# A change to a kernel

A Trainium2 kernel in Tile. Each change is traced through the code before it is run; then its result is given, and at the end why.

## The inputs

From the reference program:

~~~python
D_MODEL = 1024
BATCH = 1
SEQ = 512
DEPTH = 4
N_MIXERS = 3
EPS = 1e-6
N_GLA = (DEPTH + 2) // 3
N_SGU = (DEPTH + 1) // 3
N_FOX = DEPTH // 3
GLA_HEADS = 4
GLA_DK = D_MODEL // (2 * GLA_HEADS)
GLA_DV = D_MODEL // GLA_HEADS
GLA_KD = GLA_HEADS * GLA_DK
GLA_VD = GLA_HEADS * GLA_DV
GLA_RANK = 16
GLA_NORMALIZER = 16.0
GLA_CHUNK = 64
GLA_IN = 2 * GLA_KD + 2 * GLA_VD + GLA_RANK
SGU_WIDTH = D_MODEL
SGU_GROUPS = 4
SGU_GDIM = SGU_WIDTH // SGU_GROUPS
SGU_CHUNK = 128
SGU_IN = 3 * SGU_WIDTH
FOX_HEADS = 16
FOX_DH = 64
FOX_AD = FOX_HEADS * FOX_DH
FOX_BLOCK = 128
FOX_IN = 4 * FOX_AD + FOX_HEADS
FORGET_BIAS_INIT = 2.0
DEPTH_2 = 2
GRID_W = 64
CTX_LEN = 256
NORM_EPS = 1e-6
ROPE_THETA = 10000.0
Q_BLOCK = 128
GDN_HEADS = 8
GDN_DK = 64
GDN_DV = 64
GDN_CONV = 5
GDN_CHUNK = 64
GDN_QK_W = GDN_HEADS * GDN_DK
GDN_V_W = GDN_HEADS * GDN_DV
MLA_HEADS = 8
MLA_NOPE = 64
MLA_ROPE = 32
MLA_V = 64
MLA_Q_LORA = 256
MLA_KV_LORA = 128
NA_HEADS = 8
NA_DIM = 64
NA_WIN_H = 8
def setup_inputs(seed=0):
    out = dict(first_inputs(seed))
    for name, value in second_inputs(seed + 1).items():
        if name != "x":
            out[name + "_2"] = value
    return out
def setup_inputs(seed=0):
    import zlib
    import numpy as np
    out = dict(_drawn_inputs(seed))
    spreads = {}
    factors = {'fox_b_f': 3.976,
     'fox_g_q': 2.76,
     'fox_g_k': 2.874,
     'b_mod_2': 3.584,
     'g_pre_mix_2': 3.267,
     'g_post_mix_2': 4.303,
     'g_pre_ffn_2': 3.025,
     'g_post_ffn_2': 4.364,
     'gdn_out_norm_2': 5.771,
     'mla_q_norm_2': 8.0,
     'mla_kv_norm_2': 8.0,
     'na_rpb_2': 8.0,
     'gqa_q_norm_2': 8.0,
     'gqa_k_norm_2': 8.0}
    for name, (base, spread) in spreads.items():
        noise = np.random.default_rng([zlib.crc32(name.encode()), seed]).standard_normal(out[name].shape)
        drawn = base * np.exp(spread * noise) if base else spread * noise
        out[name] = jnp.asarray(drawn.astype(out[name].dtype))
    for name, factor in factors.items():
        out[name] = (out[name] * factor).astype(out[name].dtype)
    return out
~~~

## The kernel

This version passes the check below. Parts that the changes do not touch are left out, as marked.

~~~python
import math
from contextlib import ExitStack
import numpy as np
import concourse.bass as bass
import concourse.tile as tile
from concourse import mybir
from concourse._compat import with_exitstack
F32 = mybir.dt.float32
F32R = mybir.dt.float32r
BF16 = mybir.dt.bfloat16
U8 = mybir.dt.uint8
I32 = mybir.dt.int32
# ... lines 13 to 17 left out
D = 1024
SEQ = 512
CTX = 256
# ... lines 21 to 24 left out
        for _ in g:
# ... lines 26 to 29 left out
    def hi(self, k, s=slice(None)):
        return self.h[k // self.per][:, k % self.per, s]
    def lo(self, k, s=slice(None)):
        return self.l[k // self.per][:, k % self.per, s]
class Residual:
    def __init__(self, core, src, nt, key):
        self.core, self.src, self.nt, self.key, self.tiles = core, src, nt, key, None
# ... lines 37 to 40 left out
        self.tiles = [self.core.t("t4", (128, D)) for _ in range(self.nt)]
        for i, tl in enumerate(self.tiles):
            nc.sync.dma_start(tl, self.src[i * 128:(i + 1) * 128])
    def store(self, t, dst=None):
# ... lines 45 to 50 left out
class Core:
    def __init__(self, ctx, tc, A):
        self.ctx, self.tc, self.nc, self.A = ctx, tc, tc.nc, A
# ... lines 54 to 58 left out
        self.dp = pool("dram", 1, space=DRAM)
        self.ps = pool("ps", 1, space=PSUM)
# ... lines 61 to 63 left out
        self.bg, self.rate, self.owed = {"m": [], "c": []}, {"m": MRATE, "c": 0}, {"m": 0, "c": 0}
# ... lines 65 to 79 left out
    def t(self, tag, shape, dt=F32, bufs=2):
        tag = TAGS.get(self.sk + self.ph + ":" + tag, TAGS.get(self.sk + ":" + tag, tag))
        bufs = NBUF.get(tag, bufs)
        return self.mx.tile(list(shape), dt, name=self.nm(tag.split(":")[-1] + "_"), tag=tag, bufs=bufs)
    def small(self, tag, shape, dt=F32, bufs=4):
        return self.sm.tile(list(shape), dt, name=self.nm(tag + "_"), tag=tag, bufs=bufs)
    def const(self, shape, name, dt=F32):
        return self.cp.tile(list(shape), dt, name=name, tag=name, bufs=1)
# ... lines 88 to 94 left out
        return self.ps.tile(list(shape), dt, name=self.nm(use + "_"), tag=g, bufs=BANKS[g])
    def psA(self, shape=(128, 512), dt=F32):
        return self.bank("pa", shape, dt)
    def psP(self, shape=(128, 512), dt=F32):
        return self.bank("pp", shape, dt)
    def setup(self):
        nc, A = self.nc, self.A
        self.ident = self.const([128, 128], "ident")
# ... lines 103 to 119 left out
        ps = [self.psA() for _ in range(2)]
# ... lines 121 to 126 left out
        bias = self.col("b_mod0", 16)
# ... lines 128 to 143 left out
        nc, A = self.nc, self.A
# ... lines 145 to 179 left out
        ps = self.psA()
# ... lines 181 to 197 left out
        nc.gpsimd.tensor_tensor(y, x, self.neghalf.to_broadcast([128, width]), op=ALU.pow)
        return y
    def split(self, hi, lo, src, lo_eng=None):
        nc = self.nc
        nc.scalar.activation(hi, src, AF.Copy)
        (lo_eng or nc.vector).tensor_tensor(lo, src, hi.bitcast(F32), op=ALU.subtract)
# ... lines 204 to 208 left out
    def weights(self, W, k0, nk, c0, n):
        return self.wsplit(W[k0 * 128:(k0 + nk) * 128, c0:c0 + n].rearrange("(k p) n -> p k n", p=128), nk, n)
    def w(self, tag, nk, n, dt=F32R):
        tag = TAGS.get(self.sk + self.ph + ":" + tag, TAGS.get(self.sk + ":" + tag, tag))
        return self.wp.tile([128, nk, n], dt, name=self.nm(tag), tag=tag, bufs=NBUF[tag])
    def wsplit(self, src, nk, n):
        nc = self.nc
        raw = self.w("wr", nk, n, F32)
        nc.sync.dma_start(raw if src.shape[1] == nk else raw.rearrange("p k (a b) -> p (k a) b", b=src.shape[2]), src)
# ... lines 218 to 224 stand in the diff
        else:
            ps = [self.psP((128, 2, 256))[:, :, :n] for _ in range(nt // 2)]
            toks = [ps[t // 2][:, t % 2] for t in range(nt)]
        out.append(toks if each else ps)
        step = min(K, max(1, WSZ // n))
        ks = [(k0, min(step, K - k0)) for k0 in range(0, K, step)]
        def products(t, k0, nk, w, first, last):
            s = slice(t * 128, (t + 1) * 128)
            o = toks[t]
            for k in range(nk):
                kk = k0 + k
                nc.tensor.matmul(o, H.hi(kk, s), w[0][:, k], start=(kk == 0 and first), stop=False)
                nc.tensor.matmul(o, H.hi(kk, s), w[1][:, k], start=False, stop=False)
                nc.tensor.matmul(o, H.lo(kk, s), w[0][:, k], start=False, stop=(kk == K - 1 and last))
        if inturn:
            ws = []
            for k0, nk in ks:
                ws.append(self.weights(W, r0 + k0, nk, c0, n))
                yield
            for t in range(nt):
                for (k0, nk), w in zip(ks, ws):
# ... lines 246 to 257 stand in the diff
                each(t)
    def proj_T(self, H, ntok, W, K, cols, out, m=128):
        ps = [self.psP()[:m, :ntok] for _ in cols]
        out.append(ps)
        for o, c0 in zip(ps, cols):
            yield from self.cols_T(o, H, W, K, c0, m)
    def cols_T(self, o, H, W, K, c0, m):
        nc = self.nc
        step = min(K, max(1, WSZ // m))
        for k0 in range(0, K, step):
            nk = min(step, K - k0)
            wh, wl = self.weights(W, k0, nk, c0, m)
            for k in range(nk):
                kk = k0 + k
                nc.tensor.matmul(o, wh[:, k], H.hi(kk), start=(kk == 0), stop=False)
# ... lines 273 to 278 stand in the diff
        ps = self.psA()
        ws = []
        for k in range(8 + WM - 1):
            if k < 8:
                ws.append(self.wp.tile([128, D], F32, name=self.nm("wm"), tag="wm", bufs=WM))
                nc.sync.dma_start(ws[k], W[k * 128:(k + 1) * 128, v * D:(v + 1) * D])
# ... lines 285 to 297 left out
    def step(self, q, n=1):
        self.owed[q] += n
        while self.owed[q] >= 1:
            self.owed[q] -= 1
            if self.bg[q]:
                old, self.sk = self.sk, q
                try:
                    next(self.bg[q][0][1])
                except StopIteration:
                    self.bg[q].pop(0)
                self.sk = old
    def need(self, key):
        for q in self.bg:
            while any(k == key for k, _ in self.bg[q]):
                self.step(q)
    def drain(self, gen):
        for _ in gen:
# ... lines 315 to 321 stand in the diff
        bb = self.small("mrb", [16, 128], bufs=1)
        nc.sync.dma_start(a, scr[ic, v0 * 1024:(v0 + 2) * 1024].rearrange("(a p) -> a p", p=128))
        nc.sync.dma_start(bb, b[v0 * 1024:(v0 + 2) * 1024].rearrange("(a p) -> a p", p=128))
        nc.vector.tensor_tensor(a, a, bb, op=ALU.add)
        ps = self.psA()
        nc.tensor.transpose(ps[:, :16], a, self.ident[:16, :16])
# ... lines 328 to 341 left out
        d = self.dp.tile([1024], F32, name=self.nm("gg"), tag=self.nm("ggt"))
# ... lines 343 to 346 left out
    def bcast(self, ap, n, tag, bufs=1):
# ... lines 348 to 350 left out
    def prenorm(self, x, nt, m):
# ... lines 352 to 354 left out
        H = Split([None] * (8 // per), [None] * (8 // per), per)
        def step(t, xn=None):
            old, self.ph = self.ph, "pre"
            if t == 0:
                for part in (H.h, H.l):
                    part[:] = [self.t("t4", (128, per, n), F32R) for _ in part]
            if xn is None:
                xn = self.normed(x(t))
            s = slice(t * 128, (t + 1) * 128)
            for kh in range(2):
                ps = self.psA()
                for k in range(4):
                    kk = kh * 4 + k
                    nc.tensor.transpose(ps[:, k * 128:(k + 1) * 128], xn[:, kk * 128:(kk + 1) * 128], self.ident)
                hf = self.t("t2", [128, 4, 128])
                for k in range(4):
                    kk = kh * 4 + k
                    p, a, b = ps[:, k * 128:(k + 1) * 128], m[:, kk:kk + 1], m[:, 8 + kk:9 + kk]
                    if k in PREA:
                        nc.scalar.activation(hf[:, k], p, AF.Identity, bias=b, scale=a)
                    else:
                        nc.vector.tensor_scalar(hf[:, k], p, a, b, ALU.mult, ALU.add)
                for p0 in range(0, 4, per):
                    q = min(per, 4)
                    piece, off = (kh * 4 + p0) // per, (kh * 4 + p0) % per
                    self.split(H.h[piece][:, off:off + q, s], H.l[piece][:, off:off + q, s], hf[:, p0:p0 + q],
                               self.lo_engine("pre"))
            self.ph = old
        return H, step
    def normed(self, x):
        nc = self.nc
        sq = self.t("sq", [128, 1024])
        ss = self.small("ssn", [128, 2])
        for i in range(2):
            cs = slice(i * 512, (i + 1) * 512)
            nc.scalar.activation(sq[:, cs], x[:, cs], AF.Square, accum_out=ss[:, i:i + 1])
            if i == 0:
                nc.gpsimd.tensor_scalar(ss[:, 0:1], ss[:, 0:1], 1024 * EPS, None, ALU.add)
        r = self.rstd2(ss[:, 0:1], ss[:, 1:2])
        xn = self.t("t4", [128, 1024])
        nc.vector.tensor_scalar(xn[:, :512], x[:, :512], r, None, ALU.mult)
        nc.scalar.activation(xn[:, 512:], x[:, 512:], AF.Copy, scale=r)
        return xn
# ... lines 398 to 403 left out
    def outproj(self, O, nt, W, K, x, gg, nxt=None, dst=None):
        nc = self.nc
        O = self.Osplit(O, nt)
# ... lines 407 to 442 left out
        nc.scalar.activation(dst, z, AF.Tanh, scale=0.5)
        nc.vector.scalar_tensor_tensor(dst, dst, 1.0, z, ALU.add, ALU.mult)
    def newO(self, nt=4):
        per = 8 // nt
        return [None] * (8 // per), per
    def Opiece(self, O, k, nt=4):
        O, per = O
        p = k // per
        if O[p] is None:
            O[p] = self.t("t4", (128, per, nt * 128))
        return O[p][:, k % per]
    def Osplit(self, O, nt=4):
        O, per = O
# ... lines 456 to 458 left out
    def Odone(self, O, p, nt=4):
        O, per = O
# ... lines 461 to 464 left out
    def gla(self, H, j, O):
        nc, A = self.nc, self.A
        W = A["gla_w_in"][j]
# ... lines 468 to 499 left out
    def gla_decay(self, H, j, b):
        nc, A = self.nc, self.A
        W = A["gla_w_in"][j]
        wh, wl = self.weights(W, 0, 8, 3072, 16)
        ps = self.psA()
# ... lines 505 to 532 left out
    def gla_pairs(self, b, qT, kT, out):
        nc = self.nc
        at = self.t("t2", [128, 4, 128])
        out.append(at)
        v4 = lambda x: x.rearrange("p (c n) -> p c n", c=4)
        ps = self.psA()
# ... lines 539 to 542 left out
        for lv in range(7):
# ... lines 544 to 547 left out
            ref = w(b)[:, :, 0, s - 1:s].to_broadcast([128, nb, s])
            nc.vector.tensor_tensor(w(e)[:, :, 0], ref, w(b)[:, :, 0], op=ALU.subtract)
            nc.vector.tensor_tensor(w(e)[:, :, 1], w(b)[:, :, 1], ref, op=ALU.subtract)
            nc.scalar.activation(e, e, AF.Exp, scale=1.0 / 16)
            mix = self.t("t2", [128, 512])
            nc.gpsimd.tensor_tensor(w(mix)[:, :, 0], w(kT)[:, :, 0], w(e)[:, :, 0], op=ALU.mult)
            nc.vector.tensor_tensor(w(mix)[:, :, 1], w(qT)[:, :, 1], w(e)[:, :, 1], op=ALU.mult)
            ps = self.psA()
            for c in range(4):
                cs = slice(c * 128, (c + 1) * 128)
                nc.tensor.matmul(ps[:, cs], mix[:, cs], mix[:, cs], start=True, stop=True)
            nc.vector.copy_predicated(at, self.gmask[:, None, lv].to_broadcast([128, 4, 128]), v4(ps))
        yield
    def gla_head(self, h, b, qT, kT, v, zg, at, O):
        nc = self.nc
        v4 = lambda x: x.rearrange("p (c n) -> p c n", c=4)
        eq = self.t("t2", [128, 512])
        nc.scalar.activation(eq, b, AF.Exp, scale=1.0 / 16)
        dec = self.small("gdec", [128, 4])
        nc.vector.tensor_copy(dec, v4(eq)[:, :, 127])
        qd = self.t("t2", [128, 512])
        nc.gpsimd.tensor_tensor(qd, qT, eq, op=ALU.mult)
        ek = self.t("t2", [128, 512])
        nc.vector.tensor_tensor(v4(ek), v4(b)[:, :, 127:128].to_broadcast([128, 4, 128]), v4(b), op=ALU.subtract)
        nc.scalar.activation(ek, ek, AF.Exp, scale=1.0 / 16)
        nc.vector.tensor_tensor(ek, kT, ek, op=ALU.mult)
        ps = self.psA()
        for c in range(3):
            cs = slice(c * 128, (c + 1) * 128)
# ... lines 577 to 580 left out
        ops = [self.t("t2", [128, 2, 256]) for _ in range(2)]
        S = None
        pos = []
        for c in range(4):
            cs = slice(c * 128, (c + 1) * 128)
# ... lines 586 to 603 left out
        for kk in range(2):
# ... lines 605 to 610 left out
    def sgu(self, H, O):
        nc, A = self.nc, self.A
        W = A["sgu_w_in"][0]
# ... lines 614 to 618 left out
        ws = self.t("t2", [128, 4, 128], bufs=1)
        nc.sync.dma_start(ws, A["sgu_w_s"][0].rearrange("g t s -> t g s"))
        ps = self.psA()
# ... lines 622 to 625 left out
        st = self.small("bst", [128, 4, 4, 6], bufs=1)
# ... lines 627 to 695 left out
        for it in range(rl.shape[1]):
# ... lines 697 to 711 left out
    def fox_forget(self, H):
        nc, A = self.nc, self.A
        W = A["fox_w_in"][0]
        wh, wl = self.weights(W, 0, 8, 4096, 16)
        ps = self.psA()
        for k in range(8):
            nc.tensor.matmul(ps[:16], wh[:, k], H.hi(k), start=(k == 0), stop=False)
            nc.tensor.matmul(ps[:16], wl[:, k], H.hi(k), start=False, stop=False)
            nc.tensor.matmul(ps[:16], wh[:, k], H.lo(k), start=False, stop=(k == 7))
        bf = self.small("bf", [16, 1], bufs=1)
        nc.sync.dma_start(bf, A["fox_b_f"][0].rearrange("(h o) -> h o", o=1))
        ab, mn = self.t("t2", [16, 512]), self.t("t2", [16, 512])
        nc.scalar.activation(ab, ps[:16], AF.Abs, bias=bf)
        nc.vector.tensor_scalar(mn, ps[:16], bf, 0.0, ALU.add, ALU.min)
        nc.scalar.activation(ab, ab, AF.Exp, scale=-1.0)
        nc.scalar.activation(ab, ab, AF.Ln, bias=1.0)
# ... lines 728 to 744 stand in the diff
                hb = [slice(0, 8), slice(8, 16)]
                sq = self.t("sq", [128, 16, 64])
                ss = self.small("ss16", [128, 16], bufs=2)
                for b in range(2):
                    nc.scalar.activation(sq[:, hb[b]], x[b], AF.Square)
                nc.vector.tensor_reduce(ss, sq, AX.X, ALU.add)
                r = self.rstdN(ss, 64, 16)
# ... lines 752 to 794 stand in the diff
            n = (it + 1) * 128
            si = slice(it * 128, n)
# ... lines 797 to 805 stand in the diff
            PT = self.t("at", [128, 2, n])
            for e in range(2):
                self.turned(PT[:, e], P2[:, e], n)
            for jt in range(it + 1):
                for e in range(2):
                    c0 = (hp * 2 + e) * 64
                    nc.tensor.matmul(po[e * 64:(e + 1) * 64, si], v[:, jt, c0:c0 + 64],
                                     PT[:, e, jt * 128:(jt + 1) * 128], start=(jt == 0), stop=(jt == it))
            yield
        nc.vector.scalar_tensor_tensor(zg, zg, 0.5, self.rows(rl), ALU.mult, ALU.mult)
        nc.vector.tensor_tensor(out, zg, po, op=ALU.mult)
        yield
    def transposes(self, src, nt):
        ps = self.psA()
        m = src(0).shape[1]
# ... lines 821 to 827 stand in the diff
        for it in range(nq):
            heads = []
            for e in range(2):
# ... lines 831 to 837 stand in the diff
                for e in range(2):
                    sb = self.t("t2", [128, 512])
                    b3 = bias(e, it)
                    r3 = lambda x: x.rearrange("p (a b) -> p a b", b=b3.shape[2])
                    nc.vector.tensor_tensor(r3(sb), r3(heads[e][1][0]), b3, op=ALU.add)
                    heads[e][1][0] = sb
            self.softmax(heads, scale, rl[:, it])
            PT = [self.t("at", [128, nj * 128]) for _ in range(2)]
            for e in range(2):
                self.turned(PT[e], heads[e][0], nj * 128)
            for j in range(nj):
                for e in range(2):
                    nc.tensor.matmul(po[e * 64:(e + 1) * 64, it * 128:(it + 1) * 128], v(e, j),
                                     PT[e][:, j * 128:(j + 1) * 128], start=(j == 0), stop=(j == nj - 1))
            yield
        n = nq * 128
        sb = self.t("t2", [128, n])
        nc.scalar.copy(sb, self.rows(rl)[:, :n])
        nc.vector.tensor_tensor(out, po[:, :n], sb, op=ALU.mult)
        yield
    def rope(self, x, n, cs):
        nc = self.nc
        nt, nh = x.shape[1], x.shape[2]
        sh = [128, nt, nh, n]
        x1, x2 = x[:, :, :, 0:n], x[:, :, :, n:2 * n]
# ... lines 863 to 867 left out
        nc.vector.tensor_tensor(x2, tmp[2], tmp[3], op=ALU.add)
    def gsplit(self, hi, lo, src, g):
        self.nc.scalar.activation(hi, src, AF.Copy, scale=g)
        self.nc.vector.scalar_tensor_tensor(lo, src, g, hi.bitcast(F32), ALU.mult, ALU.subtract)
    def ffn(self, H, nt, i, x, gg, nxt=None, dst=None):
        nc, A = self.nc, self.A
        Wg, Wu, Wd = A["w_ffn_gate_2"][i], A["w_ffn_up_2"][i], A["w_ffn_down_2"][i]
# ... lines 875 to 878 left out
        for g0 in range(0, 22, 8):
            ng = min(8, 22 - g0)
            last = g0 + ng == 22
            if last:
                x.load()
                Hn, step = nxt() if nxt else (None, None)
            np_ = -(-ng // per)
            G = Split([self.t("t4", (128, per, n), F32R) for _ in range(np_)],
# ... lines 887 to 894 stand in the diff
                nc.vector.scalar_tensor_tensor(f, sg, 0.5, o[1], ALU.mult, ALU.mult)
                self.split(G.h[m // per][:, m % per], G.l[m // per][:, m % per], f)
            for c in range(4):
                o = []
                cs = slice(c * 256, (c + 1) * 256)
                def each(t):
                    yt, ps = y[t][:, cs], o[0][t]
                    if g0 == 0:
# ... lines 903 to 919 left out
    def gdn_proj(self, H, nt, key, st):
        nc, A = self.nc, self.A
        W = A["w_in_even_2"][0]
        n = nt * 128
        nch = nt * 2
        wh, wl = self.weights(W, 0, 8, 2048, 32)
        ps = self.psA()
# ... lines 927 to 936 left out
        nc.scalar.activation(sp, sp, AF.Exp, scale=-1.0)
        nc.scalar.activation(sp, sp, AF.Ln, bias=1.0)
# ... lines 939 to 972 left out
        st.update(nt=nt, n=n, key=key, dgc=dgc, dbt=dbt, glb=glb, tcols=tcols,
                  dtok=dram("tok", [3, 4, 128, nt, 128]), dsg=dram("sg", [4, 128, n]),
                  dls=dram("ls", [-(-ng // 2), 2, 2, 2, 16, 1024]), drs=dram("rs", [2, -(-ng // 2), 2, 2, 2, 16, 1024]),
                  dg=dram("g", [ng, 128, 8, 32]), dqe=dram("qe", [ng, 128, 2, 8, 64]))
        half = lambda p: [(0, p), (1, p), (0, p + 1), (1, p + 1), (2, p), (2, p + 1)]
# ... lines 978 to 992 left out
        W, n = self.A["w_in_even_2"][0], st["n"]
# ... lines 994 to 1016 left out
        nc, nt = self.nc, st["nt"]
# ... lines 1018 to 1046 left out
    def H4(e):
        return slice(e * 64, (e + 1) * 64)
    def gdn_decay(self, st, g):
        nc, H4 = self.nc, self.H4
        nt, U = st["nt"], 8
# ... lines 1052 to 1066 left out
        nc.scalar.activation(fl(E), fl(E), AF.Exp, scale=-1.0)
# ... lines 1068 to 1071 left out
        nt, n, H4 = st["nt"], st["n"], self.H4
# ... lines 1073 to 1114 left out
        nt = st["nt"]
# ... lines 1116 to 1126 left out
        H4 = self.H4
# ... lines 1128 to 1150 left out
    def gdn_back(self, st, g, O):
        nc = self.nc
        nt, n, key, tcols, glb, H4 = st["nt"], st["n"], st["key"], st["tcols"], st["glb"], self.H4
# ... lines 1154 to 1186 left out
        py = self.psA()
# ... lines 1188 to 1194 left out
        nc.scalar.activation(Y, yv, AF.Copy, scale=-1.0)
# ... lines 1196 to 1207 left out
        US = [self.t("t4", [128, 2, U, 64]) for _ in range(2)]
# ... lines 1209 to 1289 left out
    def mla_proj(self, H, nt, key, st):
        nc, A = self.nc, self.A
        W = A["w_in_even_2"][0]
# ... lines 1293 to 1311 left out
        pt = self.transposes(lambda t: kn[:, t], nt)
        self.gsplit(kvh, kvl, pt, self.col("kv_norm", 1))
        pt = self.transposes(lambda t: kp[:, t, 0], nt)
# ... lines 1315 to 1318 left out
        qn = self.t("t4", [128, nt, 256])
# ... lines 1320 to 1326 left out
        qh, ql = (self.t(f"t{nt}", [128, 2, n], F32R) for _ in range(2))
        for kk in range(2):
# ... lines 1329 to 1336 left out
        q4 = [self.t("t4", (96, per, n)) for _ in range(4 // per)]
# ... lines 1338 to 1364 left out
    def mla(self, nt, key, st, O, parts):
        nc = self.nc
        nk = CTX if key == "ctx" else CTX + SEQ
        nj = nk // 128
        W = self.A["mla_w_kv_up_2"][0].rearrange("p (h i c) -> i p h c", i=2, c=64)
        wh, wl = self.wsplit(W[1], 1, 512)
        V = [self.t("t4", (128, 2, 512)) for j0 in range(0, nj, 2)]
        for j in range(nj):
            ps = self.psA()
            _, kvh, kvl, _ = parts[j >= 2]
# ... lines 1375 to 1381 left out
        for hp in range(4):
            if hp % 2 == 0:
                qT = self.mla_q(nt, key, st["Q"], hp // 2)
                yield
            kT = [self.t("t4", (96, nk)) for _ in range(2)]
            wh, wl = self.wsplit(W[0][:, hp * 2:hp * 2 + 2], 1, 128)
            c0 = 0
            for b, (m, kvh, kvl, kpe) in enumerate(parts):
                ps = self.psA()
                for i, (a, w) in enumerate(((kvh, wh), (kvh, wl), (kvl, wh))):
                    nc.tensor.matmul(ps[:, :m], w[:, 0], a, start=(i == 0), stop=(i == 2))
                for e in range(2):
                    (nc.scalar.copy if b else nc.vector.tensor_copy)(kT[e][0:64, c0:c0 + m], ps[e * 64:(e + 1) * 64, :m])
                    nc.sync.dma_start(kT[e][64:96, c0:c0 + m], kpe[64:96])
# ... lines 1396 to 1402 stand in the diff
        nc, A = self.nc, self.A
        W = A["w_in_odd_2"][0]
        n = nt * 128
        c0 = 0 if key == "ctx" else CTX
        s = slice(c0, c0 + n)
        o = []
        yield from self.proj_tok(H, nt, W, 8, 2048, 256, o)
# ... lines 1410 to 1426 left out
        gv, done = put("gv", 0)
# ... lines 1428 to 1433 left out
        for h in range(2):
            pt = self.transposes(lambda t: kd[:, t, h].rearrange("p a c -> p (a c)"), nt)
            gk, done = put("gk", h)
# ... lines 1437 to 1439 left out
        for hp in range(0, 4, 2):
# ... lines 1441 to 1462 left out
        st = {}
# ... lines 1464 to 1469 left out
    def odd_q(self, H, st):
        nc, A = self.nc, self.A
        W = A["w_in_odd_2"][0]
        qn2, qg2 = ([self.t("t4", (128, 2, 512)) for _ in range(2)] for _ in range(2))
        qn, qg = ([x[h // 2][:, h % 2] for h in range(4)] for x in (qn2, qg2))
        st["qn"], st["qg"] = qn, qg
        for g in range(2):
# ... lines 1477 to 1484 left out
            nc.vector.tensor_reduce(ss, sq, AX.X, ALU.add)
            r = self.rstdN(ss, 64, 16)
            xn = self.t("t4", [128, 16, 64])
            for b in range(2):
                nc.vector.tensor_tensor(xn[:, hb[b]], x[b], r[:, hb[b], None].to_broadcast([128, 8, 64]), op=ALU.mult)
            nc.gpsimd.tensor_tensor(xn, xn, self.gqk[:, None, 0:64].to_broadcast([128, 16, 64]), op=ALU.mult)
            self.rope(xn.rearrange("p (t h) d -> p t h d", h=4), 32, self.rope_gqa)
            for p in range(2):
# ... lines 1493 to 1527 stand in the diff
        nc.sync.dma_start(self.dmask, A["k_dmask"])
        self.bwmask = self.const([32, 1], "bwmask", I32)
        nc.sync.dma_start(self.bwmask, A["k_bwmask"])
        self.rope_mla = (self.const([128, 4, 16], "rmc"), self.const([128, 4, 16], "rms"))
        self.rope_gqa = (self.const([128, 4, 32], "rgc"), self.const([128, 4, 32], "rgs"))
# ... lines 1533 to 1551 left out
    def na_bias(self):
        nc, A = self.nc, self.A
        nab = self.dp.tile([8, 64, 15, 64], F32, name="nab", tag="nab")
        self.nab = nab
# ... lines 1556 to 1561 left out
        for c in list(range(8)) + list(range(57, 64)):
            k0 = min(max(c - 8, 0), 48)
# ... lines 1564 to 1572 left out
        A = self.A
        self.scr = {}
        work = {"a": [], "b": []}
        for b, nl, nv, ncond, W, cn, cuts in (("a", 4, 3, 1, "w_mod", "c", (2, 3)),
                                              ("b", 2, 6, 2, "w_mod_2", "c_2", (2, 3, 5, 6))):
# ... lines 1578 to 1598 left out
    def context(self):
        A = self.A
# ... lines 1601 to 1604 left out
        def start():
            xc.load()
            H, step = self.norm_before(xc, 2, mods[0], 1, "mix", 0)
# ... lines 1608 to 1621 left out
    def norm_before(self, x, nt, scr, ic, part, i):
        v0, gain = (0, "pre_mix") if part == "mix" else (3, "pre_ffn")
        self.need(("b", i, v0 // 3 * 2))
        return self.prenorm(x, nt, self.mod_cols(scr, ic, self.A["b_mod_2"][i], v0, self.col(gain, 8, i * 8)))
    def second_block(self, H, out):
        A = self.A
# ... lines 1628 to 1630 left out
        sl = {}
        self.context_rate(8)
        yield from self.even_in(H, 4, "lat", sl)
# ... lines 1634 to 1640 stand in the diff
        yield from self.phase("oddq", self.odd_q(H, st))
        O = self.newO()
        yield from self.phase("odda", self.odd_attn(st, O))
        self.need(("b", 1, 1))
        gg = self.gate_row(mods[1], 0, bm[1], 2, A["g_post_mix_2"][1])
        nxt = lambda: self.norm_before(x, 4, mods[1], 0, "ffn", 1)
        H = yield from self.phase("out", self.outproj(O, 4, A["w_out_odd_2"][0], 8, x, gg, nxt))
        yield from self.ffn_layer(H, x, 4, mods[1], 0, 1, None, out)
    def ffn_layer(self, H, x, nt, mods, ic, i, nxt, dst=None):
        A = self.A
        self.need(("b", i, 3))
        gg = self.gate_row(mods, ic, A["b_mod_2"][i], 5, A["g_post_ffn_2"][i])
        return (yield from self.phase("ffn", self.ffn(H, nt, i, x, gg, nxt, dst)))
    def mix(self, *gens):
        live = [[g, n] for g, n in gens]
        while live:
            for it in list(live):
                for _ in range(it[1]):
                    try:
                        next(it[0])
                    except StopIteration:
                        live.remove(it)
                        break
                    yield
# ... lines 1665 to 1680 left out
    def even_out(self, x, nt, mods, ic, s, nxt):
        A = self.A
        self.need(("b", 0, 1))
# ... lines 1684 to 1689 stand in the diff
        self.gmask = self.const([128, 7, 128], "gmask", U8)
        gm = self.t("t4", [128, 7, 128])
        nc.sync.dma_start(gm, A["k_gmask"])
        nc.vector.tensor_copy(self.gmask, gm)
        self.tri = self.const([128, 128], "tri")
        nc.sync.dma_start(self.tri, A["k_tri"])
        tmp = self.t("t1", [128, 256])
# ... lines 1697 to 1702 stand in the diff
        self.x = Residual(self, self.A["x"][0], 4, "x")
        self.x.load()
    def norm_first(self, i):
        if i == 4:
            return self.norm_before(self.x, 4, self.scr["b", 0], 0, "mix", 0) if self.two else (None, None)
# ... lines 1708 to 1710 left out
    def first_block(self, dst=None):
        A, x = self.A, self.x
        H, step = self.prenorm(x, 4, self.m0)
        for t, xn in enumerate([self.normed(x(t)) for t in range(4)]):
# ... lines 1715 to 1719 left out
        for i in range(4):
            sc = self.scr["a", i]
            O = self.newO()
            self.context_rate(2 * i)
            if i % 3 == 0:
                yield from self.phase("gla", self.gla(H, i // 3, O))
                W = A["gla_w_out"][i // 3]
            elif i % 3 == 1:
                yield from self.phase("sgu", self.sgu(H, O))
                W = A["sgu_w_out"][0]
            else:
                yield from self.phase("fox", self.fox(H, O))
                W = A["fox_w_out"][0]
            self.need(("a", i, 1))
            self.context_rate(2 * i + 1)
            gg = self.gate_row(sc, 0, A["b_mod"][i], 2, A["norm_post_g"][i])
            H = yield from self.phase("out", self.outproj(O, 4, W, 8, x, gg, lambda: self.norm_first(i + 1),
                                                          dst if i == 3 else None))
# ... lines 1738 to 1743 stand in the diff
LO = {"": "ppd", "pre": "ppd"}
# ... lines 1745 to 1751 stand in the diff
    gm = np.zeros((128, 7, 128), np.float32)
    for lv in range(7):
        s = 64 >> lv
        same = (i[:, None] // (2 * s)) == (i[None, :] // (2 * s))
        gm[:, lv] = same & ((i[:, None] // s) % 2 == 0) & ((i[None, :] // s) % 2 == 1)
    tri = (i[:, None] <= i[None, :]).astype(np.float32)
    cm = np.where(i[:, None] >= i[None, :], 0.0, NEG).astype(np.float32)
    i64 = np.arange(128)[:, None] % 64
    f64 = np.arange(64)[None, :]
    dm = np.stack([f64 >= i64, f64 <= i64], 1).astype(np.float32)
    bw = ((np.arange(32) >= 8) & (np.arange(32) < 16)).astype(np.int32)[:, None]
    def rope(rot):
        t = np.arange(SEQ)
        nf = rot // 4
        inv = np.float32(10000.0) ** (-np.arange(nf, dtype=np.float32) / np.float32(nf))
        ang = np.concatenate([(t // 64).astype(np.float32)[:, None] * inv, (t % 64).astype(np.float32)[:, None] * inv], -1)
# ... lines 1768 to 1778 left out
def kernel(**inputs):
# ... lines 1780 to 1792 left out
    for i, (shape, dtype) in enumerate(_OUTS):
        dt = _mybir.dt.from_np(_np.dtype(dtype))
        outs.append(nc.dram_tensor(f"out_{i}_dram", shape, dt, kind="ExternalOutput").ap())
# ... lines 1796 to 1800 left out
~~~

## The check

Each version is built for the chip and then run in the instruction-level simulator with its race detector on. The run must end, and the outputs must be finite and agree with the reference within bounds. A version can fail by a data race, a semaphore race, a deadlock, NaN or inf, wrong values, a read of memory that it has not written, or a refusal by the build. The simulator fills memory that was never written with NaN and refuses most reads of bytes that still belong to an earlier tile. Tile gives a tile its slot at its first write; tiles of one tag take their slots in the order in which the code first writes them, while other ready work may be reordered; a deadlock over slots is found when the kernel is built.

## Change 1, to the kernel above

~~~diff
--- before.py
+++ after.py
@@ -218,7 +218,7 @@
         hi, lo = self.w("wh", nk, n), self.w("wl", nk, n)
         self.split(hi, lo, raw, self.lo_engine(self.ph))
         return hi, lo
-    def proj_tok(self, H, nt, W, K, c0, n, out, r0=0, each=None, inturn=False):
+    def proj_tok(self, H, nt, W, K, c0, n, out, r0=0, each=None, inturn=False, lead=1):
         nc = self.nc
         if inturn:
             ps = toks = [self.psP((128, 256))[:, :n] for _ in range(nt)]
@@ -246,12 +246,14 @@
                     products(t, k0, nk, w, True, True)
                 each(t)
                 self.step("m", MB)
+                self.step("c", self.tail)
                 yield
             return
-        for k0, nk in ks:
-            w = self.weights(W, r0 + k0, nk, c0, n)
+        for i in range(0, len(ks), lead):
+            ws = [(k0, nk, self.weights(W, r0 + k0, nk, c0, n)) for k0, nk in ks[i:i + lead]]
             for t in range(nt):
-                products(t, k0, nk, w, t % 2 == 0, t % 2 == 1)
+                for k0, nk, w in ws:
+                    products(t, k0, nk, w, t % 2 == 0, t % 2 == 1)
             yield
         if each:
             for t in range(nt):
@@ -273,6 +275,20 @@
                 nc.tensor.matmul(o, wl[:, k], H.hi(kk), start=False, stop=False)
                 nc.tensor.matmul(o, wh[:, k], H.lo(kk), start=False, stop=(kk == K - 1))
             yield
+    def halves_T(self, o, H, Ws, K, n):
+        nc = self.nc
+        ws = []
+        for W in Ws:
+            ws.append([self.weights(W, k0, 4, 0, 128) for k0 in range(0, K, 4)])
+            yield
+        for s in (slice(0, n // 2), slice(n // 2, n)):
+            for ps, w in zip(o, ws):
+                for kk in range(K):
+                    wh, wl = (x[:, kk % 4] for x in w[kk // 4])
+                    nc.tensor.matmul(ps[:, s], wh, H.hi(kk, s), start=(kk == 0), stop=False)
+                    nc.tensor.matmul(ps[:, s], wl, H.hi(kk, s), start=False, stop=False)
+                    nc.tensor.matmul(ps[:, s], wh, H.lo(kk, s), start=False, stop=(kk == K - 1))
+                yield
     def mods(self, scr, cname, W, ncond, v):
         nc = self.nc
         pad = self.cond[cname]
@@ -315,7 +331,7 @@
             for q in self.bg:
                 self.step(q, self.rate[q])
     def context_rate(self, i):
-        self.rate["c"] = RATES[i]
+        self.rate["c"], self.tail = RATES[i], CB[i]
     def mod_cols(self, scr, ic, b, v0, pre):
         nc = self.nc
         a = self.small("mra", [16, 128], bufs=1)
@@ -728,17 +744,21 @@
         F = self.t("t2", [16, 512])
         nc.vector.tensor_tensor_scan(F, mn, ab, 0.0, ALU.add, ALU.subtract)
         nc.vector.tensor_scalar(F, F, -8.0, None, ALU.mult)
-        return F
+        d = self.dp.tile([16, 512], F32, name="foxF", tag="foxF")
+        nc.sync.dma_start(d, F)
+        return d
     def fox(self, H, O):
         nc, A = self.nc, self.A
         W = A["fox_w_in"][0]
-        gq, gk = self.small("gq", [64, 1], bufs=1), self.small("gk", [64, 1], bufs=1)
-        nc.sync.dma_start(gq, A["fox_g_q"][0].rearrange("(h o) -> h o", o=1))
-        nc.sync.dma_start(gk, A["fox_g_k"][0].rearrange("(h o) -> h o", o=1))
-        yield
-        F = None
+        gq, gk = self.small("gq", [128, 1], bufs=1), self.small("gk", [128, 1], bufs=1)
+        for e in range(2):
+            nc.sync.dma_start(gq[self.H4(e)], A["fox_g_q"][0].rearrange("(h o) -> h o", o=1))
+            nc.sync.dma_start(gk[self.H4(e)], A["fox_g_k"][0].rearrange("(h o) -> h o", o=1))
+        nc.vector.tensor_tensor(gq, gq, gk, op=ALU.mult)
+        yield
+        dF = None
         for g in range(4):
-            def normed(i, gg, x2):
+            def normed(i, out):
                 o = []
                 yield from self.proj_tok(H, 4, W, 8, i * 1024 + g * 256, 256, o)
                 x = [a.rearrange("p t (h d) -> p (t h) d", d=64) for a in o[0]]
@@ -752,43 +772,50 @@
                 xn = self.t("t4", [128, 16, 64])
                 for b in range(2):
                     nc.vector.tensor_tensor(xn[:, hb[b]], x[b], r[:, hb[b], None].to_broadcast([128, 8, 64]), op=ALU.mult)
-                x2 += [self.t("t4", (65, 2, 512)) for _ in range(2)]
-                for h in range(4):
-                    pt = self.psA()
-                    for t in range(4):
-                        nc.tensor.transpose(pt[:64, t * 128:(t + 1) * 128], xn[:, t * 4 + h], self.ident)
-                    nc.scalar.activation(x2[h // 2][:64, h % 2], pt[:64], AF.Copy, scale=gg)
-                for p in range(2):
-                    if i == 0:
-                        nc.gpsimd.memset(x2[p][64:65], 1.0)
-                    else:
-                        nc.sync.dma_start(x2[p][64:65], F[g * 4 + 2 * p:g * 4 + 2 * p + 2, :])
-            q2, k2 = [], []
-            yield from normed(0, gq, q2)
+                out.append(xn.rearrange("p (t h) d -> p t (h d)", h=4))
+            xs = []
+            yield from normed(0, xs)
             if g == 0:
-                F = self.fox_forget(H)
+                dF = self.fox_forget(H)
                 yield
             o = []
             yield from self.proj_tok(H, 4, W, 8, 2048 + g * 256, 256, o)
             v = self.t("t4", [128, 4, 256])
             for b in range(2):
                 nc.scalar.copy(v[:, 2 * b:2 * b + 2], o[0][b])
-            yield from normed(1, gk, k2)
+            yield from normed(1, xs)
             o = []
             yield from self.proj_T(H, 512, W, 8, [3072 + g * 256, 3072 + g * 256 + 128], o)
             zg = self.t("t4", [128, 2, 512])
             for b in range(2):
                 self.silu2(zg[:, b], o[0][b])
-            qT, kT = ([x[h // 2][:, h % 2] for h in range(4)] for x in (q2, k2))
-            pairs = [self.fox_pair(hp, qT, kT, v, zg[:, hp], self.Opiece(O, g * 2 + hp)) for hp in range(2)]
-            if g < FOXM:
-                yield from pairs[0]
-                yield from pairs[1]
-            else:
-                yield from self.mix((pairs[0], 1), (pairs[1], 1))
+            for hp in range(2):
+                ops = self.fox_operands(*(x[:, :, hp * 128:(hp + 1) * 128] for x in xs), gq, dF[g * 4 + hp * 2:g * 4 + hp * 2 + 2])
+                yield from self.fox_pair(hp, ops, v, zg[:, hp], self.Opiece(O, g * 2 + hp))
             self.Odone(O, g)
-    def fox_pair(self, hp, qT, kT, v, zg, out):
-        nc = self.nc
+    def fox_operands(self, xq, xk, gain, F):
+        nc = self.nc
+        QA, KA = (self.t("t4", [128, 2, 512], F32R) for _ in range(2))
+        QB, KB = (self.t("t4", [66, 2, 512], F32R) for _ in range(2))
+        fs = self.t("t4", [66, 2, 512])
+        nc.sync.dma_start(fs[64:66], F[None].to_broadcast([2, 2, 512]))
+        nc.vector.tensor_copy(KB[64:66], fs[64:66])
+        nc.vector.scalar_tensor_tensor(KB[64:66], KB[64:66].bitcast(F32), self.second[64:66], fs[64:66], ALU.mult, ALU.add)
+        nc.gpsimd.memset(QB[64:66], 1.0)
+        pq = self.transposes(lambda t: xq[:, t], 4)
+        pk = self.transposes(lambda t: xk[:, t], 4)
+        for e in range(2):
+            r, z = self.H4(e), self.H4(1 - e)
+            nc.scalar.activation(QA[r, e], pq[r], AF.Copy, scale=gain[r])
+            nc.scalar.activation(QB[:64, e], pq[r], AF.Copy, scale=gain[r])
+            nc.vector.scalar_tensor_tensor(QA[z, e], pq[r], gain[r], QA[r, e].bitcast(F32), ALU.mult, ALU.subtract)
+            nc.scalar.copy(KA[r, e], pk[r])
+            nc.vector.tensor_copy(KA[z, e], pk[r])
+            nc.vector.tensor_tensor(KB[:64, e], pk[r], KA[r, e].bitcast(F32), op=ALU.subtract)
+        return QA, QB, KA, KB
+    def fox_pair(self, hp, ops, v, zg, out):
+        nc = self.nc
+        QA, QB, KA, KB = ops
         po = self.psA()
         rl = self.small("rlq", [128, 4, 2], bufs=4)
         for it in range(4):
@@ -797,9 +824,10 @@
             P2 = self.t("at", [128, 2, n])
             heads = []
             for e in range(2):
-                h = hp * 2 + e
                 ps = self.psA()
-                nc.tensor.matmul(ps[:, :n], qT[h][:, si], kT[h][:, :n], start=True, stop=False)
+                m = max(n, 256)
+                nc.tensor.matmul(ps[:, :m], QA[:, e, si], KA[:, e, :m], start=True, stop=False)
+                nc.tensor.matmul(ps[:, :m], QB[:, e, si], KB[:, e, :m], start=False, stop=False)
                 nc.tensor.matmul(ps[:, si], self.identb, self.cmask, start=False, stop=True)
                 heads.append((P2[:, e], [ps[:, :n]]))
             self.softmax(heads, 0.125, rl[:, it])
@@ -821,7 +849,7 @@
         for t in range(nt):
             self.nc.tensor.transpose(ps[:m, t * 128:(t + 1) * 128], src(t), self.ident)
         return ps[:m, :nt * 128]
-    def attend(self, out, nq, q, keys, v, nj, scale, bias=None):
+    def attend(self, out, nq, scores, keys, v, nj, scale, bias=None):
         nc = self.nc
         po = self.psA()
         rl = self.small("rlq", [128, nq, 2], bufs=4)
@@ -831,7 +859,7 @@
                 parts = []
                 for kap, n in keys(e):
                     ps = self.psP()
-                    nc.tensor.matmul(ps[:, :n], q(e, it), kap, start=True, stop=True)
+                    scores(e, it, ps[:, :n], kap)
                     parts.append(ps[:, :n])
                 heads.append((self.t("at", [128, nj * 128]), parts))
             if bias is not None:
@@ -887,8 +915,11 @@
                       [self.t("t4", (128, per, n), F32R) for _ in range(np_)], per)
             for m in range(ng):
                 o = [self.psP()[:, :n] for _ in range(2)]
-                for b, W in ((0, Wg), (1, Wu)):
-                    yield from self.cols_T(o[b], H, W, 8, (g0 + m) * 128, 128)
+                if g0 + m == 0 and nt == 4 and HALF:
+                    yield from self.halves_T(o, H, (Wg, Wu), 8, n)
+                else:
+                    for b, W in ((0, Wg), (1, Wu)):
+                        yield from self.cols_T(o[b], H, W, 8, (g0 + m) * 128, 128)
                 sg = self.t("t2", [128, n])
                 self.silu2(sg, o[0])
                 f = self.t("t2", [128, n])
@@ -1396,7 +1427,8 @@
                 c0 += m
             yield
             yield from self.attend(
-                self.Opiece(O, 4 + hp, nt), nt, lambda e, it: qT[hp % 2 * 2 + e][:, it * 128:(it + 1) * 128],
+                self.Opiece(O, 4 + hp, nt), nt, lambda e, it, ps, k: nc.tensor.matmul(
+                    ps, qT[hp % 2 * 2 + e][:, it * 128:(it + 1) * 128], k, start=True, stop=True),
                 lambda e: [(kT[e][:, b * bn:(b + 1) * bn], bn) for b in range(nk // bn)],
                 lambda e, j: V[j // 2][:, j % 2, (hp * 2 + e) * 64:(hp * 2 + e + 1) * 64], nj, 96 ** -0.5)
     def odd_kv(self, H, nt, key, st):
@@ -1493,35 +1525,73 @@
                 pt = self.transposes(lambda t: xn.rearrange("p (t h) d -> p t (h d)", h=4)[:, t, p * 128:(p + 1) * 128], 4)
                 nc.scalar.copy(qg[g * 2 + p], pt)
             yield
+        for g in range(2):
             o = []
             yield from self.proj_T(H, SEQ, W, 8, [g * 256, g * 256 + 128], o)
             for b in range(2):
                 nc.scalar.activation(qn[g * 2 + b], o[0][b], AF.Copy, scale=0.125)
+            if g == 0:
+                st["first"] = self.odd_operands(st, 0)
             yield
     def odd_attn(self, st, O):
         nc, A = self.nc, self.A
-        half = lambda e: slice(e * 64, (e + 1) * 64)
         self.need("nab")
-        for hp in range(4):
-            bias = []
-            for e in range(2):
-                h = hp * 2 + e
-                b = self.t("t4", [128, 16, 64])
-                for rr in range(2):
-                    nc.sync.dma_start(b[rr * 64:(rr + 1) * 64, rr:rr + 15], self.nab[h])
-                bias.append(b)
-            yield
-            yield from self.attend(
-                self.Opiece(O, hp), 4, lambda e, it: st["qn"][hp][half(e), it * 128:(it + 1) * 128],
-                lambda e: [(st["nk"][hp][half(e), CTX:], 512), (st["nk"][hp][half(e), :CTX], CTX)],
-                lambda e, j: st["nv"][hp][:, (j + 2) % 6, e * 64:(e + 1) * 64],
-                6, 1.0, lambda e, it: bias[e][:, 7 - 2 * it:15 - 2 * it])
-        for hp in range(4):
-            kh = hp // 2
-            yield from self.attend(
-                self.Opiece(O, 4 + hp), 4, lambda e, it: st["qg"][hp][half(e), it * 128:(it + 1) * 128],
-                lambda e: [(st["gk"][kh][half(e), b * 384:(b + 1) * 384], 384) for b in range(2)],
-                lambda e, j: st["gv"][0][:, j, kh * 64:(kh + 1) * 64], 6, 0.125)
+        ops = [st["first"]]
+        for hp in range(1, 9):
+            if hp < 8:
+                ops.append(self.odd_operands(st, hp, ops))
+            yield from self.odd_pair(hp - 1, st, O, *ops[hp - 1])
+    def odd_operands(self, st, hp, before=()):
+        if hp < 4:
+            return self.attn_queries(st["qn"][hp], hp % 2), self.attn_keys(st["nk"][hp], hp % 2)
+        kh = hp // 2 - 2
+        q = self.attn_queries(st["qg"][hp - 4], hp % 2)
+        return q, before[hp - 1][1] if hp % 2 else self.attn_keys(st["gk"][kh], kh)
+    def attn_queries(self, q, par):
+        nc = self.nc
+        n = q.shape[1]
+        hi = [self.w(("cwr", "wh")[par], 1, n)[:, 0] for _ in range(2)]
+        lo = self.w(("cwh", "wh")[par], 1, n)[:, 0]
+        for e in range(2):
+            r, z = self.H4(e), self.H4(1 - e)
+            nc.vector.tensor_copy(hi[e][r], q[r])
+            nc.scalar.copy(hi[e][z], q[r])
+            nc.gpsimd.tensor_tensor(lo[r], q[r], hi[e][r].bitcast(F32), op=ALU.subtract)
+        return hi, lo
+    def attn_keys(self, k, par):
+        nc = self.nc
+        x = [self.w(("cwl", "wl")[par], 1, SEQ)[:, 0] for _ in range(2)]
+        c = self.w(("cwh", "wh")[par], 2, CTX)
+        out = [(x[e], c[:, e]) for e in range(2)]
+        for e in range(2):
+            r, z = self.H4(e), self.H4(1 - e)
+            for dst, src in zip(out[e], (k[:, CTX:], k[:, :CTX])):
+                KHI(nc)(dst[r], src[r])
+                nc.vector.tensor_tensor(dst[z], src[r], dst[r].bitcast(F32), op=ALU.subtract)
+        return out
+    def odd_pair(self, hp, st, O, q, keys):
+        nc = self.nc
+        qh, ql = q
+        def scores(e, it, ps, kap):
+            s, r = slice(it * 128, (it + 1) * 128), self.H4(e)
+            nc.tensor.matmul(ps, qh[e][:, s], kap, start=True, stop=False)
+            nc.tensor.matmul(ps, ql[r, s], kap[r], start=False, stop=True)
+        ks = lambda e: [(keys[e][0], SEQ), (keys[e][1], CTX)]
+        O = self.Opiece(O, hp)
+        if hp >= 4:
+            kh = hp // 2 - 2
+            yield from self.attend(O, 4, scores, ks, lambda e, j: st["gv"][0][:, (j + 2) % 6, kh * 64:(kh + 1) * 64],
+                                   6, 0.125)
+            return
+        bias = []
+        for e in range(2):
+            b = self.t("t4", [128, 16, 64])
+            for rr in range(2):
+                nc.sync.dma_start(b[rr * 64:(rr + 1) * 64, rr:rr + 15], self.nab[hp * 2 + e])
+            bias.append(b)
+        yield
+        yield from self.attend(O, 4, scores, ks, lambda e, j: st["nv"][hp][:, (j + 2) % 6, e * 64:(e + 1) * 64],
+                               6, 1.0, lambda e, it: bias[e][:, 7 - 2 * it:15 - 2 * it])
     def consts2(self):
         nc, A = self.nc, self.A
         self.dmask = self.const([128, 2, 64], "dmask")
@@ -1634,7 +1704,9 @@
         self.need("c_scan")
         self.context_rate(10)
         yield from self.mix((self.even_gdn(4, sl), GM[0]), (self.even_mla(4, "lat", sl), GM[1]))
+        self.context_rate(11)
         H = yield from self.even_out(x, 4, mods[0], 0, sl, lambda: self.norm_before(x, 4, mods[1], 0, "mix", 1))
+        self.context_rate(13)
         self.need("c_odd")
         st = self.odd_state()
         yield from self.phase("oddkv", self.odd_kv(H, 4, "lat", st))
@@ -1684,6 +1756,8 @@
         gg = self.gate_row(mods, ic, A["b_mod_2"][0], 2, A["g_post_mix_2"][0])
         ffn = lambda: self.norm_before(x, nt, mods, ic, "ffn", 0)
         H = yield from self.phase("out", self.outproj(s["O"], nt, A["w_out_even_2"][0], 8, x, gg, ffn))
+        if nt == 4:
+            self.context_rate(12)
         return (yield from self.ffn_layer(H, x, nt, mods, ic, 0, nxt))
     def consts1(self):
         nc, A = self.nc, self.A
@@ -1697,6 +1771,9 @@
         nc.sync.dma_start(tmp[:, :128], A["k_cmask"])
         self.cmask = self.const([128, 128], "cmask", BF16)
         nc.vector.tensor_copy(self.cmask, tmp[:, :128])
+        self.second = self.const([66, 1], "second")
+        nc.gpsimd.memset(self.second[64:66], -1.0)
+        nc.gpsimd.memset(self.second[64:65], 0.0)
         self.identb = self.const([128, 128], "identb", BF16)
         nc.vector.tensor_copy(self.identb, self.ident)
     def load_x(self):
@@ -1738,6 +1815,9 @@
         self.H = H
 NBUF = {"at": 4, "sq": 1, "t4": 27, "wr": 5, "wh": 4, "wl": 4, "cwr": 2, "cwh": 2, "cwl": 2,  "t2": 11, "t1": 4}
 WM, WSZ = 2, 512
+HALF = True
+KHI = lambda nc: nc.vector.tensor_copy
+CB = (0,) * 11 + (1, 2, 0)
 SUBST = 4
 TAGS = {"c:wr": "cwr", "c:wh": "cwh", "c:wl": "cwl"}
 BANKS, ROLES = {"pp": 4, "pa": 4}, {}
@@ -1745,7 +1825,7 @@
 PREA = (3,)
 MRATE, MB = 0.6, 3
 FOXM = 4
-RATES, GM = (0, 0, 0.8, 0.3, 0.2, 0.4, 0.5, 0.4, 0.9, 0.7, 1.1), (1, 1)
+RATES, GM = (0, 0, 0.8, 0.3, 0.2, 0.4, 0.5, 0.4, 0.9, 0.7, 1.1, 0, 0, 0), (1, 1)
 BPOS = (2, 3, 5, 7, 9, 9, 9, 9, 9)
 def shape_consts():
     i = np.arange(128)
~~~

### Trace

1. Hunks in order.
 - `proj_tok`: new `lead=1`, and `self.step("c", self.tail)` in the inturn branch.
 - `halves_T`: new; four `wh`/`wl` tiles held, two `pp` banks written in column halves.
 - `context_rate`: also sets `self.tail` from `CB`.
 - `fox_forget`: F goes to DRAM tile `foxF`.
 - `fox`: gains [128,1], operands `QA,KA` [128,2,512] and `QB,KB,fs` [66,2,512] in `t4`.
 - `fox_pair`: two F32R matmuls of width `max(n,256)`.
 - `attend`: takes `scores`; the mla call is adapted.
 - `odd_*`: operands in `cwr/cwh/cwl/wh/wl`, built one pair ahead.
 - Rates 11, 12 and 13, constant `second`, and tables `CB`, `RATES`, `KHI`, `HALF`.

2. `proj_tok` with `lead=1`: n=256 gives step 2, so `ks` holds (0,2),(2,2),(4,2),(6,2). `ks[i:i+1]` yields one weight pair per trip, and the products run for t=0..3 with the same flags. The emitted work is that of the old loop.

3. Can `self.step("c", self.tail)` re-enter its own generator? It would if the context itself runs an inturn projection while tail is 1 or 2, since `next(self.bg["c"][0][1])` would then hit a running generator. An inturn call holds every weight of `ks` in `ws` at once. In the context, `wh` maps to `cwh`, with two slots. An ffn column call has n=256 and, in its last group, K=6: three tiles. A K=8 outproj at n=256 has four. Two slots could not hold them all at once, so the passing code likely does not run inturn in the context at that width. The inturn argument at the call sites is left out, so outproj's width is unseen.

4. Is `self.tail` set before use? `first_block` calls `self.context_rate(2 * i)` before its outproj. `CB` has 11+3=14 entries and `RATES` now has 14, so indices 11, 12 and 13 exist. At 13 the tail is 0, and `need("c_odd")` drains the rest. Inside an inturn t-trip main's bank has already been consumed by `each(t)`, and the context's weights use other tags.

5. `halves_T`: per W, k0=0 and 4, each 4*128=512 elements. Two Ws give 4 `wh` and 4 `wl`, against NBUF 4 and 4; `wr` needs 4 of 5. Yields in between run "m" (`wm`), which does not take `wh`; the rate of "c" is 0 there. Does `start=(kk == 0)` on the second half destroy the first? The Trainium skill's PSUM page says `first_mm` clears bits of the bank, not data. The first half has finished all 8 kk for that bank by then, and the second half writes columns 256..511. The sums stand. Index check: kk=5 reads `w[1]`, slice 1, which is k0=4 plus 1.

6. Fox gains: `gq[self.H4(e)]` fills partitions 0-63 and 64-127, then gq becomes gq*gk. Applying the product to q alone leaves the dot product unchanged, and k is now only normalised.

7. Forget rows: for g=3, hp=1 the slice is rows 14..16. `F[None].to_broadcast([2, 2, 512])` gives two copies of both heads for `fs[64:66]`. `second` is -1 at 65 and 0 at 64 after two ordered memsets on the same Pool core's partitions. KB row 64 becomes round(F); row 65 becomes F-round(F). QB rows are 1.0, so their sum is F, as the old single row gave. All inputs of that instruction start at partition 64. Only `second[64:66]` is read, and exactly that was written.

8. Score products: `QA[r]`=qh, `QA[z]`=q-qh, `KA[r]`=kh, `KA[z]`=kh, giving qh·kh+ql·kh. `QB[:64]`=qh and `KB[:64]`=k-kh, giving qh·kl. For e=1, r is 64..127 and QB still gets rows 0..63 from `pq[r]`. Every row of all four tiles is written for both e before `fox_pair`. Each two-input Vector op has one PSUM input and SBUF inputs starting on r, so the two-PSUM-input limit is not met. The Pool engine touches only QB in SBUF.

9. Width: at it=0, n=128 and m=256; columns 128..255 are computed from written KA/KB and never read, since heads take `ps[:, :n]`. At it=1 m=256, and at it=3 m=512, one bank. The mask is still added on `si` only. `pq` and `pk` take two of four `pa` banks and are released before `po` is written.

10. `t4` pressure: at pair time the old code held q2 (2), k2 (2), v and zg; now xs (2), v, zg and four operands, with `fs` dying early. That is about two more live, against 27 slots shared with H, O and the context. The hidden Odone and context bodies prevent a total. This stays an open risk of a slot deadlock.

11. Odd operands, `cwh` with two slots: hp=0 takes lo0 and c0. hp=1 is built before pair 0 and asks for c1 in `wh`; hp=2 is built before pair 1 and asks for lo2 and c2 in `cwh`. Does pair 0 wait on it? The first writes of lo2 and c2 wait for lo0 and c0, which die at pair 0's matmuls. Those need `at`, `t4` and PSUM tiles and no later `cwh` tile, and ready work may pass the blocked copy. Then lo4 and c4 wait for lo2 and c2, released by pair 2. At hp=6, lo6 follows lo4, released by pair 4; c6 is in `wh`, and c4, whose last reader is pair 5, keeps the other `cwh` slot. No cycle appears. `wh` takes 4 of 4 for hp=1 and hp=3, and 3 for hp=5 and hp=7 with c6 as the fourth, `wl` 2 of 4, `cwr` and `cwl` 2 of 2, each reused after a pair earlier in code or one that does not depend on it.

12. `st["first"]` is made after g=0, when qn[0] is written, and uses only cw tags, so g=1's weights keep `wh`/`wl`. `need("c_odd")` precedes it, so the context's own use of cw tags has been traced by then.

13. Odd arithmetic: `qh[e]` has rounded q on both halves, and keys are kh on r and k-kh on z; `ql[r]`·`kap[r]` adds ql·kh. `lo` is filled by e=0 and e=1 in its two halves. Row tiles: the K=64 product of each head follows a full-array product in a PSUM tile of that head alone, so no pair of disjoint row tiles shares a PSUM tile.

14. Key order is now SEQ then CTX for both kinds. `(j + 2) % 6` gives 2,3,4,5,0,1, matching `gv` as well as `nv`. For hp=5, `before[4][1]` is the pair-4 keys with kh=0; hp=6 and 7 use kh=1. The bias covers the first 512 as before, and mla's lambda issues the former matmul.

15. Weighing: no certain fault is found. The riskiest new access is the one-ahead `cwh` write of lo2 and c2, closed by pair 0 needing no later `cwh` tile, with `cwh` at 2. What remains is `t4` occupancy in fox (deadlock) and the reentrancy question of step 3, with a smaller doubt on the Pool memset into F32R, on which the Trainium skill does not say. The forecast is a pass.

Verdict before the run: it passes the check (chance of passing: 79 in 100).

### Result

The version was refused by the build.

~~~text
AssertionError: memset: ap has dtype dt.float32r, which MEMSET cannot write (the compiler back end fails NEFF generation with NCC_IXCG864, an ISA check); memset a float32 bitcast of the access pattern instead, ap.bitcast(dt.float32), which fills it with the constant's float32 bits (a float32r matmul truncates the low 12 mantissa bits of whatever the tile holds)
  line 1808, in first_block: yield from self.phase("fox", self.fox(H, O))
  line 74, in phase: next(gen)
  line 793, in fox: ops = self.fox_operands(*(x[:, :, hp * 128:(hp + 1) * 128] for x in xs), gq, dF[g * 4 + hp * 2:g * 4 + hp * 2 + 2])
  line 804, in fox_operands: nc.gpsimd.memset(QB[64:66], 1.0)
~~~

## Trying a fix

The message says that MEMSET cannot write dt.float32r. In `fox_operands`, `QB, KB` are allocated with F32R, and the line that the change added, `nc.gpsimd.memset(QB[64:66], 1.0)`, passes that dtype straight through. The old `fox` filled its row of ones in a float32 tile, so the slip came with the F32R operands. Step 15 held it only as a small doubt. The two rows must still be ones for the matmul against `KB[64:66]`. A float32 bitcast at the memset supplies that and keeps the tile F32R: 1.0 has a zero mantissa, so truncating 12 bits loses nothing. The added memsets of `self.second` write a tile of the default F32 and need no change.

~~~diff
--- before.py
+++ after.py
@@ -802,5 +802,5 @@
         nc.vector.tensor_copy(KB[64:66], fs[64:66])
         nc.vector.scalar_tensor_tensor(KB[64:66], KB[64:66].bitcast(F32), self.second[64:66], fs[64:66], ALU.mult, ALU.add)
-        nc.gpsimd.memset(QB[64:66], 1.0)
+        nc.gpsimd.memset(QB[64:66].bitcast(F32), 1.0)
         pq = self.transposes(lambda t: xq[:, t], 4)
         pk = self.transposes(lambda t: xk[:, t], 4)
~~~

The memset now sees float32, which the message itself proposes, and writes the same bytes of the same tile, so slots and dependencies stay as traced. The build stopped inside `fox`, so everything traced after it is untested: the `t4` occupancy with `QA`, `QB`, `KA`, `KB` and `fs`, and the odd operands in `cwh` and `wh`. A slot deadlock there is the main remaining risk; the recounted tags fit, so a pass is likelier. Chance of passing: 82 in 100.

The patched version passed the check.

The run confirms the cause: with the float32 bitcast the build went through and the whole check passed, so neither the `t4` nor the `cwh` doubt showed as a deadlock. For `t4` the words "the recounted tags fit" went beyond the printed code, because bodies that share the tag are left out; only the run settles it. The patch cures the fault, adds no ordering and gives up no part of the change. The printed lines show no other memset into an F32R tile. The patched version was not run on a chip.

## Why change 1 failed

The deciding rule comes from the message: MEMSET cannot write an access pattern of dtype float32r, and the message offers a float32 bitcast of that pattern instead. Before the change, `nc.gpsimd.memset(x2[p][64:65], 1.0)` was protected by its tile, `self.t("t4", (65, 2, 512))`, which took the default `dt=F32`. No value, slot or ordering is involved.

On a chip. The build refuses this version, so no program exists and nothing reaches a chip.

The trace in hindsight. Step 7 took "QB rows are 1.0" as a fact about values and did not ask whether memset may write an F32R tile. Step 8 checked the new operands for PSUM inputs and start partitions but not for dtype, and passed over the instruction with "The Pool engine touches only QB in SBUF". Step 15 did name the doubt, "the Pool memset into F32R", but ranked it below two others and left it unsettled, so its forecast of a pass was wrong.

The printed code gave a warning. The removed memset wrote an F32 tile, and the two new memsets of `self.second` write F32 as well. The added code uses `.bitcast(F32)` where it reads an F32R tile as an elementwise input, but did not at this write.

The `t4` deadlock risk of step 10 did not appear in the patched version.

To carry over. When a change gives a tile the dtype F32R, check each instruction that writes it for the dtypes it may write. By this message a memset into such a tile needs the float32 bitcast of the access pattern.
